# A change to a kernel

A Trainium2 kernel in Tile for eight cores. Each change is traced through the code before it is run; then its result is given, and at the end why.

## The inputs

From the reference program:

~~~python
D_MODEL = 1024
BATCH = 1
SEQ = 2048
DEPTH = 2
N_A_LAYERS = DEPTH // 2
N_B_LAYERS = DEPTH - N_A_LAYERS
CHUNK = 128
A_EXPAND = 2
A_WIDTH = A_EXPAND * D_MODEL
A_GROUPS = 16
A_GROUP_DIM = A_WIDTH // A_GROUPS
HEAD_DIM = 64
N_Q_HEADS = D_MODEL // HEAD_DIM
N_KV_HEADS = max(1, N_Q_HEADS // 8)
Q_PER_KV = N_Q_HEADS // N_KV_HEADS
B_WIDTH = N_Q_HEADS * HEAD_DIM
KV_WIDTH = N_KV_HEADS * HEAD_DIM
WINDOW = 128
ROPE_THETA = 10000.0
EPS = 1e-5
kernel_name = "yoco_gmlp_swa_sink_hybrid"
_drawn_inputs = setup_float32
def setup_float32(seed: int = 0) -> dict:
    key = jax.random.key(0)
    ks = jax.random.split(key, 20)
    f32 = jnp.float32
    nrm = lambda k, shp, sc: jax.random.normal(k, shp, f32) * sc
    return {
        "x": nrm(ks[0], (BATCH, SEQ, D_MODEL), 1.0),
        "a_norm_g": 1.0 + nrm(ks[1], (N_A_LAYERS, D_MODEL), 0.02),
        "a_w_in": nrm(ks[2], (N_A_LAYERS, D_MODEL, 3 * A_WIDTH), D_MODEL ** -0.5),
        "a_ln_g": 1.0 + nrm(ks[3], (N_A_LAYERS, A_WIDTH), 0.02),
        "a_ln_b": nrm(ks[4], (N_A_LAYERS, A_WIDTH), 0.02),
        "a_ws": nrm(ks[5], (N_A_LAYERS, A_GROUPS, CHUNK, CHUNK), 0.5 * CHUNK ** -0.5),
        "a_bs": 1.0 + nrm(ks[6], (N_A_LAYERS, A_GROUPS, CHUNK), 0.02),
        "a_w_out": nrm(ks[7], (N_A_LAYERS, A_WIDTH, D_MODEL), 0.5 * A_WIDTH ** -0.5),
        "kv_norm_g": 1.0 + nrm(ks[8], (D_MODEL,), 0.02),
        "w_kv": nrm(ks[9], (D_MODEL, 2 * KV_WIDTH), D_MODEL ** -0.5),
        "b_kv": nrm(ks[10], (2 * KV_WIDTH,), 0.02),
        "b_norm_g": 1.0 + nrm(ks[11], (N_B_LAYERS, D_MODEL), 0.02),
        "b_w_in": nrm(ks[12], (N_B_LAYERS, D_MODEL, 2 * B_WIDTH), D_MODEL ** -0.5),
        "b_bq": nrm(ks[13], (N_B_LAYERS, B_WIDTH), 0.02),
        "b_sinks": nrm(ks[14], (N_B_LAYERS, N_Q_HEADS), 1.0),
        "b_w_out": nrm(ks[15], (N_B_LAYERS, B_WIDTH, D_MODEL), B_WIDTH ** -0.5),
        "final_norm_g": 1.0 + nrm(ks[16], (D_MODEL,), 0.02),
    }
def setup_float32(seed=0):
    import zlib
    import numpy as np
    out = dict(_drawn_inputs(seed))
    spreads = {}
    factors = {'a_norm_g': 5.861,
     'a_ln_g': 8.0,
     'a_ln_b': 8.0,
     'a_bs': 8.0,
     'kv_norm_g': 8.0,
     'b_kv': 4.956,
     'b_norm_g': 8.0,
     'b_bq': 8.0,
     'b_sinks': 64.0,
     'final_norm_g': 8.179}
    for name, (base, spread) in spreads.items():
        noise = np.random.default_rng([zlib.crc32(name.encode()), seed]).standard_normal(out[name].shape)
        drawn = base * np.exp(spread * noise) if base else spread * noise
        out[name] = __import__('jax').numpy.asarray(drawn.astype(out[name].dtype))
    for name, factor in factors.items():
        out[name] = (out[name] * factor).astype(out[name].dtype)
    return out
def setup_inputs():
    return {k: jnp.asarray(v).astype(jnp.bfloat16) for k, v in setup_float32(0).items()}
~~~

## The kernel

This version passes the check below.

~~~python
import ml_dtypes
import numpy as np
from concourse import bass, mybir
from concourse.libnrt import PhysicalAddress, get_dma_mask_from_physical, logical_to_physical_core_id
BF = mybir.dt.bfloat16
F32 = mybir.dt.float32
ALU = mybir.AluOpType
ACT = mybir.ActivationFunctionType
AX = mybir.AxisListType
EPS = 1e-5
NEG = -1.0e30
def input_shard_spec():
    return {"x": (None, ("core_a", "core_b", "hbm"), None)}
def _tables():
    pos = np.arange(2048, dtype=np.float32)
    inv = (np.float32(10000.0) ** (-np.arange(0, 64, 2, dtype=np.float32) / np.float32(64))).astype(np.float32)
    ang = (pos[:, None] * inv[None, :]).astype(np.float32)
    cos, sin = np.cos(ang), np.sin(ang)
    t = np.concatenate([cos, cos, -sin, sin], axis=1).astype(np.float32)
    t = t.reshape(8, 2, 128, 128).transpose(0, 2, 1, 3).reshape(8, 128, 256)
    neg = np.zeros((8, 128, 1), np.float32)
    neg[0] = NEG / 64
    return np.ascontiguousarray(np.concatenate([t, neg], axis=2))
def _masks():
    p, f = np.arange(128)[:, None], np.arange(128)[None, :]
    mc, ml = (f >= p), (f <= p)
    m = np.concatenate([mc, ml], axis=1)
    return np.ascontiguousarray(m.astype(ml_dtypes.bfloat16))
def kernel(tc, ins, outs):
    with tc.manual_schedule(engines={mybir.EngineType.PE, mybir.EngineType.Activation, mybir.EngineType.DVE, mybir.EngineType.SP}):
        _kernel(tc, ins, outs)
def _kernel(tc, ins, outs):
    nc = tc.nc
    out = outs[0]
    table = nc.inline_tensor(_tables(), name="rope_table")
    eye_t = nc.inline_tensor(np.eye(128, dtype=ml_dtypes.bfloat16), name="eye_table")
    mask_t = nc.inline_tensor(_masks(), name="mask_table")
    with tc.tile_pool(name="const", bufs=1) as cp, tc.tile_pool(name="work", bufs=2) as wk, \
            tc.tile_pool(name="wts", bufs=13) as wp, \
            tc.tile_pool(name="ps", bufs=1, space=bass.MemoryType.PSUM) as pp:
        def bank(i, shape, dt=F32):
            return pp.tile(shape, dt, tag=f"b{i}", name=f"ps{i}")
        ident = cp.tile([128, 128], BF, name="ident")
        nc.scalar.dma_start(ident[:], eye_t[:, :])
        gla = cp.tile([8, 128], BF, name="gla")
        x = cp.tile([128, 2, 1024], BF, name="x")
        nc.sync.dma_start(x[:, 0, :], ins["x"][0, 0:128, :])
        nc.sync.dma_start(gla[:], ins["a_norm_g"][0].rearrange("(k p) -> k p", p=128))
        nc.sync.dma_start(x[:, 1, :], ins["x"][0, 128:256, :])
        wv = ins["a_w_in"][0].rearrange("(k p) n -> p k n", p=128)
        def wload(view, k0, n0, eng=nc.sync):
            t = wp.tile([128, 4, 512], BF, tag="w", name="w")
            eng.dma_start(t[:], view[:, k0:k0 + 4, n0:n0 + 512])
            return t
        def wload_rows(view, f0):
            t = wp.tile([128, 2, 1024], BF, tag="w", name="wr")
            nc.sync.dma_start(t[:], view[:, f0:f0 + 2, :])
            return t
        Wv = []
        for nb in range(2):
            Wv.append([wload(wv, k0, 2048 + nb * 512) for k0 in (0, 4)])
            if nb == 1:
                ws = cp.tile([128, 1, 2048], BF, name="ws", tag="T4a")
                nc.sync.dma_start_transpose(ws[:], ins["a_ws"][0].rearrange("g t s -> (g t) s"))
        masks = cp.tile([128, 256], BF, name="masks")
        mc4 = masks[:, 0:128].unsqueeze(1).to_broadcast([128, 4, 128])
        mc = masks[:, 0:128]
        gl = cp.tile([48, 128], BF, name="gl")
        nc.gpsimd.dma_start(gl[16:32, :], ins["a_ln_g"][0].rearrange("(k p) -> k p", p=128))
        nc.gpsimd.dma_start(gl[32:48, :], ins["a_ln_b"][0].rearrange("(k p) -> k p", p=128))
        nc.gpsimd.dma_start(gl[0:8, :], ins["b_norm_g"][0].rearrange("(k p) -> k p", p=128))
        nc.gpsimd.dma_start(gl[8:16, :], ins["kv_norm_g"][:].rearrange("(k p) -> k p", p=128))
        nc.gpsimd.dma_start(masks[:], mask_t[:, :])
        bqr = cp.tile([1, 1024], BF, name="bqr")
        nc.gpsimd.dma_start(bqr[:], ins["b_bq"][:])
        bkvr = cp.tile([1, 256], BF, name="bkvr")
        nc.gpsimd.dma_start(bkvr[:], ins["b_kv"][:].rearrange("(o n) -> o n", o=1))
        sk = cp.tile([128, 16], BF, name="sk")
        nc.gpsimd.dma_start(sk[:], ins["b_sinks"][0].partition_broadcast(128))
        tab = cp.tile([128, 257], F32, name="tab")
        pid = nc.gpsimd.partition_id()
        nc.gpsimd.dma_start(tab[:], table[bass.ds(pid, 1), :, :].rearrange("o p n -> (o p) n"))
        mhalf = cp.tile([128, 1], F32, name="mhalf")
        nc.vector.memset(mhalf[:], -0.5)
        ones = cp.tile([128, 512], BF, name="ones")
        nc.vector.memset(ones[:], 1.0)
        ones_f = cp.tile([128, 128], F32, name="ones_f")
        nc.vector.memset(ones_f[:], 1.0)
        warm = bank(7, [128, 512])
        act_table = cp.tile([128, 1], F32, name="act_table")
        nc.scalar.activation(act_table[:], mhalf[:], ACT.Silu)
        for _ in range(5):
            nc.tensor.matmul(warm[:], ones[:, 0:128], ones[:], start=True, stop=True)
        def pow_rs(dst, src, scale):
            t = wk.tile([128, 1], F32, tag="pw", name="pw")
            nc.vector.tensor_scalar(t[:], src, scale, EPS, ALU.mult, ALU.add)
            nc.gpsimd.tensor_tensor(dst, t[:], mhalf[:], ALU.pow)
        ga_ps = bank(6, [128, 8], BF)
        nc.tensor.transpose(ga_ps[:], gla[:], ident[0:8, 0:8])
        ag = cp.tile([128, 8], F32, name="ag")
        nc.vector.tensor_copy(ag[:], ga_ps[:])
        ident_f = cp.tile([128, 128], F32, name="ident_f")
        xT = cp.tile([128, 8, 256], BF, name="xT", tag="T4d")
        rx = cp.tile([128, 2], F32, name="rx")
        ssx = [wk.tile([128, 1], F32, tag="ss", name="ss") for c in range(2)]
        for c in range(2):
            junk = wk.tile([128, 1024], BF, tag="junk", name="junk", bufs=1)
            nc.scalar.activation(junk[:], x[:, c, :], ACT.Square, accum_out=ssx[c][:])
            for hh in range(2):
                tp = bank(c * 2 + hh, [128, 4, 128], BF)
                for k in range(4):
                    kk = hh * 4 + k
                    nc.tensor.transpose(tp[:, k, :], x[:, c, kk * 128:(kk + 1) * 128], ident[:])
                nc.vector.tensor_tensor(xT[:, hh * 4:hh * 4 + 4, c * 128:(c + 1) * 128], tp[:], ag[:, hh * 4:hh * 4 + 4].unsqueeze(2).to_broadcast([128, 4, 128]), ALU.mult)
        Wv += [[wload(wv, k0, 2048 + nb * 512, nc.scalar) for k0 in (0, 4)] for nb in (2, 3)]
        Wu, Wg = [], []
        for nb in range(4):
            Wg.append([wload(wv, k0, 4096 + nb * 512) for k0 in (0, 4)])
            Wu.append([wload(wv, k0, nb * 512) for k0 in (0, 4)])
            if nb == 0:
                bsb = cp.tile([128, 16, 128], BF, name="bsb", tag="gath1")
                nc.sync.dma_start(bsb[:].rearrange("p g t -> p (g t)"), ins["a_bs"][0].rearrange("g t -> (g t)").partition_broadcast(128))
        wov = ins["a_w_out"][0].rearrange("(k p) n -> p k n", p=128)
        Wo = [wload_rows(wov, f) for f in range(0, 16, 2)]
        wkv = cp.tile([128, 8, 256], BF, name="wkv")
        nc.sync.dma_start(wkv[:], ins["w_kv"][:].rearrange("(k p) n -> p k n", p=128))
        fg = cp.tile([128, 1024], BF, name="fg")
        nc.sync.dma_start(fg[:], ins["final_norm_g"][:].partition_broadcast(128))
        wbv = ins["b_w_in"][0].rearrange("(k p) n -> p k n", p=128)
        Wbq = [[wload(wbv, k0, nb * 512) for k0 in (0, 4)] for nb in range(2)]
        Wbg = [[wload(wbv, k0, 1024 + nb * 512) for k0 in (0, 4)] for nb in range(2)]
        wbo = ins["b_w_out"][0].rearrange("(k p) n -> p k n", p=128)
        Wbo = [wload_rows(wbo, f) for f in range(0, 8, 2)]
        vraw_ = cp.tile([128, 2, 2048], F32, name="vraw", tag="T16")
        vraw = [vraw_[:, c, :] for c in range(2)]
        vst = [cp.tile([128, 4, 6], F32, name=f"vst{c}") for c in range(2)]
        vh_ = cp.tile([128, 2, 2048], BF, name="vh", tag="T8b")
        vh = [vh_[:, c, :] for c in range(2)]
        wsT = cp.tile([128, 16, 128], BF, name="wsT", tag="T4b")
        Cc = cp.tile([128, 16, 128], F32, name="Cc", tag="T8a")
        rx2 = cp.tile([128, 2], F32, name="rx2")
        rb = cp.tile([128, 256], F32, name="rb")
        gt = cp.tile([128, 48], F32, name="gt")
        gt32 = cp.tile([128, 16], F32, name="gt32")
        def vblock(nb):
            pss = [bank(4 + c if nb == 0 else nb * 2 % 4 + c, [128, 512]) for c in range(2)]
            for kh in ((0, 8),) if nb else ((0, 4), (4, 8)):
                for c in range(2):
                    for k in range(*kh):
                        nc.tensor.matmul(pss[c][:], xT[:, k, c * 128:(c + 1) * 128], Wv[nb][k // 4][:, k % 4, :], start=(k == 0), stop=(k == 7))
            for c in range(2):
                nc.scalar.copy(vraw[c][:, nb * 512:(nb + 1) * 512], pss[c][:])
                nc.vector.bn_stats(vst[c][:, nb, :], pss[c][:])
        vblock(0)
        for c in range(2):
            pow_rs(rx[:, c:c + 1], ssx[c][:], 1.0 / 1024)
        nc.vector.tensor_copy(ident_f[:], ident[:])
        nc.vector.tensor_tensor(rx2[:], rx[:], rx[:], ALU.mult)
        dgs = []
        for c in range(2):
            dg = wk.tile([128, 128], F32, tag="dg", name="dg")
            nc.vector.tensor_scalar(dg[:], ident_f[:], rx[:, c:c + 1], None, ALU.mult)
            dgs.append(dg)
        vblock(1)
        rb_ps = bank(7, [128, 256])
        for c in range(2):
            nc.tensor.matmul(rb_ps[:, c * 128:(c + 1) * 128], ones_f[:], dgs[c][:], start=True, stop=True)
        nc.scalar.copy(rb[:], rb_ps[:])
        gt_ps = bank(6, [128, 48], BF)
        nc.tensor.transpose(gt_ps[:], gl[:], ident[0:48, 0:48])
        nc.vector.tensor_copy(gt[:], gt_ps[:])
        lng, lnb = gt[:, 16:32], gt[:, 32:48]
        nc.vector.tensor_scalar(gt32[:], gt[:, 0:16], 32.0, None, ALU.mult)
        bg, kvg = gt32[:, 0:8], gt32[:, 8:16]
        nc.vector.tensor_tensor(wsT[:], ws[:].rearrange("p o (g t) -> p (o g) t", g=16), mc.unsqueeze(1).to_broadcast([128, 16, 128]), ALU.mult)
        vblock(2)
        rss = {}
        def cc_mm(q):
            rs = bank(4 + q, [128, 4, 128])
            nc.tensor.matmul(rs[:].rearrange("p a b -> p (a b)"), ones[:, 0:128], wsT[:, q * 4:q * 4 + 4, :].rearrange("p a b -> p (a b)"), start=True, stop=True)
            rss[q] = rs
        def make_cc(q):
            for g in range(4):
                gi = q * 4 + g
                nc.scalar.activation(Cc[:, gi, :], rss[q][:, g, :], ACT.Copy, scale=lnb[:, gi:gi + 1])
            sl_ = slice(q * 4, q * 4 + 4)
            nc.gpsimd.tensor_tensor(Cc[:, sl_, :], Cc[:, sl_, :], bsb[:, sl_, :], ALU.add)
        vblock(3)
        for q in range(4):
            cc_mm(q)
        mv = cp.tile([128, 2, 2], F32, name="mv")
        for c in range(2):
            nc.vector.bn_aggr(mv[:, c, :], vst[c][:].rearrange("p a b -> p (a b)"))
        sv_ = cp.tile([128, 2], F32, name="sv_")
        nc.vector.tensor_tensor(sv_[:], mv[:, :, 1], rx2[:], ALU.mult)
        nc.vector.tensor_scalar(sv_[:], sv_[:], EPS, None, ALU.add)
        rv = cp.tile([128, 2], F32, name="rv")
        nc.gpsimd.tensor_tensor(rv[:], sv_[:], mhalf[:].to_broadcast([128, 2]), ALU.pow)
        sc_ = cp.tile([128, 2], F32, name="sc_")
        nm = cp.tile([128, 1], F32, name="nm")
        def make_vh():
            nc.vector.tensor_tensor(sc_[:], rv[:], rx[:], ALU.mult)
            nc.vector.tensor_scalar(nm[:], mv[:, 1, 0:1], sc_[:, 1:2], -1.0, ALU.mult, ALU.mult)
            nc.vector.tensor_scalar(vh[0][:], vraw[0][:], mv[:, 0, 0:1], sc_[:, 0:1], ALU.subtract, ALU.mult)
            nc.scalar.activation(vh[1][:], vraw[1][:], ACT.Identity, bias=nm[:], scale=sc_[:, 1:2])
        yT = cp.tile([128, 16, 256], BF, name="yT", tag="T8c")
        uss = {}
        LAG = 3
        for i in range(16 + LAG):
            if i < 16:
                nb, co = i // 4, (i % 4) * 128
                ps_u, ps_g = bank(i % 2, [128, 256]), bank(2 + i % 2, [128, 256])
                for k in range(8):
                    nc.tensor.matmul(ps_g[:], Wg[nb][k // 4][:, k % 4, co:co + 128], xT[:, k, :], start=(k == 0), stop=(k == 7))
                for k in range(8):
                    nc.tensor.matmul(ps_u[:], Wu[nb][k // 4][:, k % 4, co:co + 128], xT[:, k, :], start=(k == 0), stop=(k == 7))
                gs = wk.tile([128, 256], F32, tag="gs", name="gs")
                nc.vector.tensor_tensor(gs[:], ps_g[:], rb[:], ALU.mult)
                sl = wk.tile([128, 256], F32, tag="sl", name="sl")
                nc.scalar.activation(sl[:], gs[:], ACT.Silu)
                us = wk.tile([128, 256], F32, tag="us", name="us", bufs=4)
                nc.vector.tensor_tensor(us[:], ps_u[:], sl[:], ALU.mult)
                uss[i] = us
                if i == 0:
                    make_vh()
                if i < 4:
                    make_cc(i)
            m = i - LAG
            if m >= 0:
                ps_s = bank(4 + m % 4, [128, 256])
                for c in range(2):
                    nc.tensor.matmul(ps_s[:, c * 128:(c + 1) * 128], vh[c][:, m * 128:(m + 1) * 128], wsT[:, m, :], start=True, stop=True)
                s2 = wk.tile([128, 2, 128], F32, tag="s2", name="s2")
                nc.vector.scalar_tensor_tensor(s2[:], ps_s[:].rearrange("p (c t) -> p c t", c=2), lng[:, m:m + 1], Cc[:, m, :].unsqueeze(1).to_broadcast([128, 2, 128]), ALU.mult, ALU.add)
                s3 = wk.tile([128, 256], F32, tag="s3", name="s3", bufs=2)
                nc.gpsimd.tensor_tensor(s3[:], uss[m][:], rb[:], ALU.mult)
                nc.vector.tensor_tensor(yT[:, m, :], s2[:].rearrange("p c t -> p (c t)"), s3[:], ALU.mult)
        nc.scalar.activation(act_table[:], mhalf[:], ACT.Exp)
        mli = cp.tile([128, 128], mybir.dt.int32, name="mli")
        nc.vector.tensor_copy(mli[:], masks[:, 128:256])
        skn = cp.tile([128, 16], F32, name="skn")
        for n in range(2):
            for hf in range(2):
                nc.vector.tensor_scalar(skn[:, n * 8 + hf * 4:n * 8 + hf * 4 + 4], sk[:, n * 8:n * 8 + 8].rearrange("p (j h) -> p h j", h=2)[:, hf, :], -1.0, None, ALU.mult)
        khalo = [cp.tile([128, 256], BF, name=f"khalo{hf}") for hf in range(2)]
        for hf in range(2):
            rows = slice(64 - hf * 64, 128 - hf * 64)
            nc.vector.tensor_scalar(khalo[hf][rows, :], ones[rows, 0:256], tab[rows, 256:257], None, ALU.mult)
        fg32 = cp.tile([128, 1024], F32, name="fg32", tag="T4e")
        hres = [cp.tile([128, 1024], F32, name=f"hres{c}") for c in range(2)]
        hsp = cp.tile([128, 4, 1024], BF, name="hsp", tag="T8b")
        hhi, hlo = [hsp[:, c, :] for c in range(2)], [hsp[:, 2 + c, :] for c in range(2)]
        hTk_ = cp.tile([128, 2, 8, 128], BF, name="hTk", tag="T4a")
        hTb_ = cp.tile([128, 2, 8, 128], BF, name="hTb", tag="T4b")
        hTk, hTb = [hTk_[:, c] for c in range(2)], [hTb_[:, c] for c in range(2)]
        def rnorm32_part(n, ps, base, hr):
            ss = wk.tile([128, 1], F32, tag=f"ss{n}", name="ss")
            sl_ = slice(n * 512, n * 512 + 512)
            nc.vector.tensor_tensor(hr[:, sl_], ps[:], base[:, sl_], ALU.add)
            junk = wk.tile([128, 512], BF, tag="junk2", name="junk2")
            nc.scalar.activation(junk[:], hr[:, sl_], ACT.Square, accum_out=ss[:])
            return ss
        def rnorm32_end(dst, s_):
            t = wk.tile([128, 1], F32, tag="pw", name="pw")
            nc.vector.tensor_scalar(t[:], s_[0][:], s_[1][:], 1024 * EPS, ALU.add, ALU.add)
            nc.gpsimd.tensor_tensor(dst, t[:], mhalf[:], ALU.pow)
        def wa_mm(c, pss, f0, f1):
            for f in range(f0, f1):
                for n in range(2):
                    nc.tensor.matmul(pss[n][:], yT[:, f, c * 128:(c + 1) * 128], Wo[f // 2][:, f % 2, n * 512:(n + 1) * 512], start=(f == 0), stop=(f == 15))
        rhs_ = {}
        def hchain_a(c, pss):
            rhs_[c] = wk.tile([128, 1], F32, tag="rh", name="r")
            rnorm32_end(rhs_[c][:], [rnorm32_part(n, pss[n], x[:, c, :], hres[c]) for n in range(2)])
        def hchain_b(c):
            r = rhs_[c]
            for n in range(2):
                sl_ = slice(n * 512, n * 512 + 512)
                nc.scalar.activation(hhi[c][:, sl_], hres[c][:, sl_], ACT.Copy, scale=r[:])
                nc.vector.scalar_tensor_tensor(hlo[c][:, sl_], hres[c][:, sl_], r[:], hhi[c][:, sl_], ALU.mult, ALU.subtract)
        def transpose_h_pe(c):
            tps = []
            for q in range(2):
                tp = bank(q, [128, 4, 128])
                for k in range(4):
                    kk = (q * 4 + k) * 128
                    nc.tensor.matmul(tp[:, k, :], hhi[c][:, kk:kk + 128], ident[:], start=True, stop=False)
                    nc.tensor.matmul(tp[:, k, :], hlo[c][:, kk:kk + 128], ident[:], start=False, stop=True)
                tps.append(tp)
            return tps
        def hT_dve(dst, gn, tps, c, q):
            sl_ = slice(q * 4, q * 4 + 4)
            nc.vector.tensor_tensor(dst[c][:, sl_, :], tps[q][:], gn[:, sl_].unsqueeze(2).to_broadcast([128, 4, 128]), ALU.mult)
        def hTk_act(tps, c, q):
            for k in range(4):
                nc.scalar.activation(hTk[c][:, q * 4 + k, :], tps[q][:, k, :], ACT.Copy, scale=kvg[:, q * 4 + k:q * 4 + k + 1])
        kvb = [cp.tile([128, 384], BF, name=f"kvb{i}") for i in range(3)]
        def rope(dst_a, dst_b, ps, n, c):
            cosb = tab[:, c * 128:c * 128 + 64].unsqueeze(1).to_broadcast([128, n, 64])
            p3 = ps.rearrange("p (h d) -> p h d", d=64)
            b3 = dst_b.rearrange("p (h d) -> p h d", d=64)
            nc.vector.tensor_tensor(dst_a.rearrange("p (h d) -> p h d", d=64), p3, cosb, ALU.mult)
            for hf in range(2):
                s_ = tab[:, c * 128 + 64 + hf * 32:c * 128 + 96 + hf * 32].unsqueeze(1).to_broadcast([128, n, 32])
                nc.vector.tensor_tensor(b3[:, :, hf * 32:hf * 32 + 32], p3[:, :, (1 - hf) * 32:(2 - hf) * 32], s_, ALU.mult)
        krs = {}
        vf = [cp.tile([128, 128], F32, name=f"vf{c}") for c in range(2)]
        vd = [cp.tile([128, 128], BF, name=f"vd{c}") for c in range(2)]
        def v_diff(c):
            nc.gpsimd.tensor_tensor(vd[c][:], vf[c][:], kvb[c][:, 256:384], ALU.subtract)
        def kv_mm(c):
            ps = bank(2, [128, 256])
            for k in range(8):
                nc.tensor.matmul(ps[:], hTk[c][:, k, :], wkv[:, k, :], start=(k == 0), stop=False)
            nc.tensor.matmul(ps[:], ones[0:1, 0:128], bkvr[:], start=False, stop=True)
            nc.scalar.copy(kvb[1 + c][:, 256:384], ps[:, 128:256])
            nc.scalar.copy(vf[c][:], ps[:, 128:256])
            krs[c] = ps
        def k_rope(c):
            ps = krs[c]
            ra = wk.tile([128, 128], F32, tag="ka", name="ra")
            rb_ = wk.tile([128, 128], F32, tag="kb", name="rb_")
            rope(ra[:], rb_[:], ps[:, 0:128], 2, c)
            kr = wk.tile([128, 2, 2, 64], BF, tag="kr", name="kr")
            for d in range(2):
                nc.vector.tensor_tensor(kr[:, :, d, :], ra[:].rearrange("p (h d) -> p h d", d=64), rb_[:].rearrange("p (h d) -> p h d", d=64), ALU.add)
            krs[c] = kr
        def k_tr(c):
            tp = bank(3, [128, 2, 128], BF)
            for h in range(2):
                nc.tensor.transpose(tp[:, h, :], krs[c][:, h, :, :].rearrange("p a b -> p (a b)"), ident[:])
            nc.scalar.copy(kvb[1 + c][:, 0:256], tp[:].rearrange("p a b -> p (a b)"))
        sg_ = cp.tile([128, 2, 1024], F32, name="sg", tag="T8a")
        sg = [sg_[:, c] for c in range(2)]
        gps = {}
        def gate_parts(c, n):
            ps = bank(6 + n, [128, 512])
            gps[c, n] = ps
            for k in range(8):
                yield nc.tensor.matmul(ps[:], hTb[c][:, k, :], Wbg[n][k // 4][:, k % 4, :], start=(k == 0), stop=(k == 7))
            if (c, n) != (0, 1):
                gate_tanh(c, n)
        def gate_tanh(c, n):
            nc.scalar.activation(sg[c][:, n * 512:(n + 1) * 512], gps[c, n][:], ACT.Tanh, scale=0.5)
        def gate_end(c, n):
            sl_ = slice(n * 512, n * 512 + 512)
            nc.vector.scalar_tensor_tensor(sg[c][:, sl_], sg[c][:, sl_], 1.0, gps[c, n][:], ALU.add, ALU.mult)
        qT_ = cp.tile([128, 4, 4, 128], BF, name="qT", tag="T4c")
        qT = [[qT_[:, 2 * c + n] for n in range(2)] for c in range(2)]
        qrs = {}
        def q_parts(c, n, bk):
            ps = bank(bk, [128, 512])
            qrs[c, n] = ps
            for k in range(8):
                yield nc.tensor.matmul(ps[:], hTb[c][:, k, :], Wbq[n][k // 4][:, k % 4, :], start=(k == 0), stop=False)
            yield nc.tensor.matmul(ps[:], ones[0:1, 0:128], bqr[:, n * 512:(n + 1) * 512], start=False, stop=True)
        def q_mm(*args):
            for _ in q_parts(*args):
                pass
        def q_rope(c, n):
            ps = qrs[c, n]
            a = wk.tile([128, 512], F32, tag="qa", name="qa")
            b = wk.tile([128, 512], F32, tag="qb", name="qb")
            rope(a[:], b[:], ps[:], 8, c)
            qr = wk.tile([128, 512], BF, tag="qr", name="qr")
            nc.gpsimd.tensor_tensor(qr[:], a[:], b[:], ALU.add)
            qrs[c, n] = qr
        def q_tr(c, n, bk, evac=nc.scalar.copy):
            tp = bank(bk, [128, 4, 128], BF)
            for j in range(4):
                nc.tensor.transpose(tp[:, j, :], qrs[c, n][:, j * 128:(j + 1) * 128], ident[:])
            if c == 1:
                evac(qT[c][n][:], tp[:])
            else:
                for hf in range(2):
                    rows = slice(hf * 64, hf * 64 + 64)
                    evac(qT0[hf][n][rows], tp[rows])
        yy = cp.tile([128, 4, 1024], BF, name="yy", tag="T8c")
        yB = [yy[:, c] for c in range(2)]
        qT0 = [qT[0], [yy[:, 2, n * 512:(n + 1) * 512].rearrange("p (j t) -> p j t", j=4) for n in range(2)]]
        nc.gpsimd.memset(qT_[64:128, 0:2], 1.0)
        nc.gpsimd.memset(yy[0:64, 2], 1.0)
        units = [(c, n, hf) for c in (1, 0) for n in range(2) for hf in range(2)]
        st = {}
        def hs(t, n, hf):
            return t[:, n * 512:(n + 1) * 512].rearrange("p (j h d) -> p h j d", h=2, d=64)[:, hf, :, :]
        def scores(u):
            c, n, hf = units[u]
            prev, cur = kvb[c], kvb[c + 1]
            rows = slice(hf * 64, hf * 64 + 64)
            b0 = u % 2 * 2
            pps, cps = bank(b0, [128, 4, 128]), bank(b0 + 1, [128, 4, 128])
            for j in range(4):
                if c == 0:
                    nc.tensor.matmul(pps[:, j, :], qT0[hf][n][:, j, :], khalo[hf][:, n * 128:(n + 1) * 128], start=True, stop=True)
                else:
                    nc.tensor.matmul(pps[:, j, :], qT[c][n][rows, j, :], prev[rows, n * 128:(n + 1) * 128], start=True, stop=True)
            qc = qT[1][n] if c else qT0[hf][n]
            for j in range(4):
                nc.tensor.matmul(cps[:, j, :], qc[rows, j, :], cur[rows, n * 128:(n + 1) * 128], start=True, stop=True)
            st[u] = dict(pps=pps, cps=cps)
        def select(u):
            s = st[u]
            nc.vector.copy_predicated(s["pps"][:], mli[:].unsqueeze(1).to_broadcast([128, 4, 128]), s["cps"][:])
        def rowmax(u):
            s = st[u]
            s["mx"] = wk.tile([128, 4], F32, tag="mx", name="mx")
            nc.vector.reduce_max(s["mx"][:], s["pps"][:], AX.X)
        def negmax(u):
            c, n, hf = units[u]
            s = st[u]
            s0 = n * 8 + hf * 4
            nb = wk.tile([128, 4], F32, tag="nb", name="nb")
            nc.vector.scalar_tensor_tensor(nb[:], s["mx"][:], -0.125, skn[:, s0:s0 + 4], ALU.mult, ALU.min)
            es = wk.tile([128, 4], F32, tag="es", name="es")
            nc.gpsimd.tensor_tensor(es[:], nb[:], skn[:, s0:s0 + 4], ALU.subtract)
            s["nb"], s["es"] = nb, es
        def exps(u):
            c, n, hf = units[u]
            s = st[u]
            P = wk.tile([128, 4, 128], BF, tag="P", name="P")
            dn = wk.tile([128, 4], F32, tag="dn", name="dn")
            for j in range(4):
                nc.scalar.activation(P[:, j, :], s["pps"][:, j, :], ACT.Exp, bias=s["nb"][:, j:j + 1], scale=0.125, accum_out=dn[:, j:j + 1])
            nc.scalar.activation(s["es"][:], s["es"][:], ACT.Exp)
            den = wk.tile([128, 4], F32, tag="den", name="den")
            nc.gpsimd.tensor_tensor(den[:], dn[:], s["es"][:], ALU.add)
            s["P"], s["den"] = P, den
        def p_tr(u, bk=4, evac=nc.scalar.copy):
            c, n, hf = units[u]
            s = st[u]
            tp = bank(bk, [128, 4, 128], BF)
            for j in range(4):
                nc.tensor.transpose(tp[:, j, :], s["P"][:, j, :], ident[:])
            pr = wk.tile([128, 4, 128], BF, tag="pr", name="pr")
            evac(pr[:], tp[:])
            s["pr"] = pr
        def recip(u):
            c, n, hf = units[u]
            s = st[u]
            den = s["den"]
            nc.vector.reciprocal(den[:], den[:])
            sd = wk.tile([128, 4, 64], F32, tag="sd", name="sd")
            nc.gpsimd.tensor_tensor(sd[:], hs(sg[c], n, hf), den[:].unsqueeze(2).to_broadcast([128, 4, 64]), ALU.mult)
            s["sd"] = sd
        def pmask(u):
            s = st[u]
            pr = s["pr"]
            pTc = wk.tile([128, 4, 128], BF, tag="pTc", name="pTc")
            nc.vector.tensor_tensor(pTc[:], pr[:], mc4, ALU.mult)
            s["pTc"] = pTc
        def pv(u, bk=5):
            c, n, hf = units[u]
            s = st[u]
            vp = kvb[c][:, 256 + n * 64:256 + n * 64 + 64]
            vc = vd[c][:, n * 64:n * 64 + 64]
            o = bank(bk, [128, 4, 64])
            for j in range(4):
                nc.tensor.matmul(o[:, j, :], s["pr"][:, j, :], vp, start=True, stop=False)
                nc.tensor.matmul(o[:, j, :], s["pTc"][:, j, :], vc, start=False, stop=True)
            s["o"] = o
        def y_out(u):
            c, n, hf = units[u]
            s = st[u]
            nc.vector.scalar_tensor_tensor(hs(yB[c], n, hf), s["o"][:], 0.5, s["sd"][:], ALU.mult, ALU.mult)
        yBT = [yy[:, 2 + c].rearrange("p (k r) -> p k r", k=8) for c in range(2)]
        fo_ = cp.tile([128, 2, 1024], BF, name="fo", tag="T4d")
        fo = [fo_[:, c] for c in range(2)]
        def y_tr(c, ns, bk, evac=nc.scalar.copy):
            tp = bank(bk, [128, 4 * len(ns), 128], BF)
            for k in range(4 * len(ns)):
                kk = (ns[0] * 4 + k) * 128
                nc.tensor.transpose(tp[:, k, :], yB[c][:, kk:kk + 128], ident[:])
            evac(yBT[c][:, ns[0] * 4:ns[0] * 4 + 4 * len(ns), :], tp[:])
        def wb_parts(c, n, ps, k0, k1):
            for k in range(k0, k1):
                yield nc.tensor.matmul(ps[:], yBT[c][:, k, :], Wbo[k // 2][:, k % 2, n * 512:(n + 1) * 512], start=(k == 0), stop=(k == 7))
        def wb_mm(*args):
            for _ in wb_parts(*args):
                pass
        fin = {}
        def final_part(c, i, ps, lo, w):
            if i == 0:
                fin[c] = [wk.tile([128, 1024], F32, tag="h2", name="h2", bufs=1), wk.tile([128, 1], F32, tag="rh", name="r"), []]
            h2, r, sums = fin[c]
            nc.vector.tensor_tensor(h2[:, lo:lo + w], ps, hres[c][:, lo:lo + w], ALU.add)
        def final_sq(c, i, lo, w, dve=False):
            h2, r, sums = fin[c]
            ss = wk.tile([128, 1], F32, tag=f"ss{i}", name="ss")
            junk = wk.tile([128, 512], BF, tag="junk2", name="junk2")
            if dve:
                nc.vector.scalar_tensor_tensor(junk[:, 0:w], h2[:, lo:lo + w], 1.0, h2[:, lo:lo + w], ALU.mult, ALU.mult, accum_out=ss[:])
            else:
                nc.scalar.activation(junk[:, 0:w], h2[:, lo:lo + w], ACT.Square, accum_out=ss[:])
            sums.append(ss)
        def final_eps(c):
            s0 = fin[c][2][0]
            nc.vector.tensor_scalar(s0[:], s0[:], 1024 * EPS, None, ALU.add)
        def final_r(c):
            h2, r, sums = fin[c]
            if len(sums) == 2:
                rnorm32_end(r[:], sums)
            else:
                t = wk.tile([128, 1], F32, tag="pw", name="pw")
                nc.vector.tensor_scalar(t[:], sums[2][:], sums[1][:], sums[0][:], ALU.add, ALU.add)
                nc.gpsimd.tensor_tensor(r[:], t[:], mhalf[:], ALU.pow)
        h2gs = {}
        def final_gain(c):
            h2g = wk.tile([128, 512], F32, tag="h2g", name="h2g", bufs=1)
            nc.gpsimd.tensor_tensor(h2g[:], fin[c][0][:, 0:512], fg32[:, 0:512], ALU.mult)
            h2gs[c] = h2g
        def final_b(c):
            h2, r, _ = fin[c]
            if c in h2gs:
                nc.scalar.activation(fo[c][:, 0:512], h2gs[c][:], ACT.Copy, scale=r[:])
            for n in range(1 if c in h2gs else 0, 2):
                sl_ = slice(n * 512, n * 512 + 512)
                nc.vector.scalar_tensor_tensor(fo[c][:, sl_], h2[:, sl_], r[:], fg32[:, sl_], ALU.mult, ALU.mult)
        gath = [cp.tile([128, 8, 1024], BF, name=f"gath{c}", tag=["T16", "gath1"][c]) for c in range(2)]
        with tc.collective(replica_groups=[list(range(8))], shared_outs=[kvb[0][:], gath[0][:], gath[1][:]], sems=10) as cc:
            def send_halo():
                for arm in tc.SwitchCoreId([mybir.EngineType.Pool], n=512):
                    rank = arm.logical % 8
                    nxt = logical_to_physical_core_id(arm.logical - rank + (rank + 1) % 8, arm.node_id_4)
                    pa = PhysicalAddress.from_phys(nxt, node_id=arm.node_id_4)
                    mask = get_dma_mask_from_physical(arm.pa.phys, nxt)
                    cc.remote_dma(kvb[0][:], kvb[2][:], remote_sem=cc.sems[0], pid=pa.pnc, routing_id=pa.rid, dma_engine_mask=mask)
                    prv = logical_to_physical_core_id(arm.logical - rank + (rank + 7) % 8, arm.node_id_4)
                    cc.wait_inc(cc.sems[0], bin(get_dma_mask_from_physical(prv, arm.pa.phys)).count("1"), acquire=[kvb[0][:]])
            def store(c, parts, local):
                for arm in tc.SwitchCoreId([mybir.EngineType.Pool, mybir.EngineType.SP], n=512):
                    rank = arm.logical % 8
                    dstc = logical_to_physical_core_id(arm.logical - rank, arm.node_id_4)
                    if rank == 0:
                        nc.sync.dma_start(out[0, c * 128:(c + 1) * 128, :], fo[c][:])
                        tot = 0
                        for r in range(1, 8):
                            sp = logical_to_physical_core_id(arm.logical + r, arm.node_id_4)
                            tot += bin(get_dma_mask_from_physical(sp, dstc)).count("1")
                        dv = out[0].rearrange("(r c p) n -> c p r n", r=8, c=2)[c]
                        for s, n0, n1 in parts:
                            cc.wait_inc(cc.sems[s], tot, acquire=[gath[c][:, :, n0:n1]])
                            nc.sync.dma_start(dv[:, 1:8, n0:n1], gath[c][:, 1:8, n0:n1])
                    else:
                        pa = PhysicalAddress.from_phys(dstc, node_id=arm.node_id_4)
                        mask = get_dma_mask_from_physical(arm.pa.phys, dstc)
                        for s, n0, n1 in parts:
                            cc.remote_dma(gath[c][:, rank, n0:n1], fo[c][:, n0:n1], remote_sem=cc.sems[s], pid=pa.pnc, routing_id=pa.rid, dma_engine_mask=mask, local_sem=local)
                        if c == 0:
                            cc.wait_inc(local, 8 * bin(mask).count("1"), acquire_for_writing=[fo_[:]], block_collective=True)
            def ps2(b0):
                return [bank(b0 + n, [128, 512]) for n in range(2)]
            p1 = [bank(0, [128, 512]), bank(2, [128, 512])]
            wa_mm(1, p1, 0, 16)
            nc.scalar.activation(fg32[:], fg[:], ACT.Copy, scale=32.0)
            hchain_a(1, p1)
            hchain_b(1)
            p0 = ps2(4)
            wa_mm(0, p0, 0, 13)
            tps = transpose_h_pe(1)
            for q in range(2):
                hT_dve(hTb, bg, tps, 1, q)
                hTk_act(tps, 1, q)
            wa_mm(0, p0, 13, 16)
            hchain_a(0, p0)
            q_mm(1, 0, 6)
            q_rope(1, 0)
            kv_mm(1)
            hchain_b(0)
            k_rope(1)
            q_mm(1, 1, 5)
            tps = transpose_h_pe(0)
            hT_dve(hTk, kvg, tps, 0, 0)
            hTk_act(tps, 0, 1)
            q_rope(1, 1)
            q_tr(1, 0, 4)
            k_tr(1)
            send_halo()
            queue = [gate_parts(1, 0), gate_parts(1, 1), q_parts(0, 0, 6), q_parts(0, 1, 4), gate_parts(0, 0), gate_parts(0, 1)]
            def fill(count):
                for _ in range(count):
                    while queue:
                        try:
                            next(queue[0])
                            break
                        except StopIteration:
                            queue.pop(0)
            def fill_end():
                for _ in queue.pop(0):
                    pass
            fill(4)
            kv_mm(0)
            hT_dve(hTb, bg, tps, 0, 0)
            k_rope(0)
            hT_dve(hTb, bg, tps, 0, 1)
            v_diff(1)
            v_diff(0)
            fill_end()
            fill(4)
            k_tr(0)
            gate_end(1, 0)
            fill(2)
            scores(0)
            scores(1)
            select(0)
            select(1)
            rowmax(0)
            negmax(0)
            rowmax(1)
            negmax(1)
            fill_end()
            q_tr(1, 1, 5)
            exps(0)
            exps(1)
            fill_end()
            gate_end(1, 1)
            q_rope(0, 0)
            wbp = {}
            def wb1(n, k0):
                if k0 == 0:
                    wbp[1, n] = bank(6 if n == 0 else 1, [128, 512])
                wb_mm(1, n, wbp[1, n], k0, k0 + 4)
            V = nc.vector.tensor_copy
            for a in range(2, 7):
                if a == 2:
                    fill(2)
                scores(a)
                p_tr(a - 2, {2: 5, 3: 7}.get(a, 4))
                if a == 6:
                    wb1(0, 0)
                if a == 5:
                    fill(1)
                    y_tr(1, (0,), 6)
                if a >= 3:
                    pv(a - 3)
                select(a)
                recip(a - 2)
                rowmax(a)
                if a >= 3:
                    y_out(a - 3)
                negmax(a)
                pmask(a - 2)
                exps(a)
                if a == 2:
                    fill_end()
                    for hf in range(2):
                        rows = slice(hf * 64, hf * 64 + 64)
                        nc.gpsimd.tensor_copy(khalo[hf][rows, :], kvb[0][rows, 0:256])
                    q_tr(0, 0, 5, V)
                elif a == 3:
                    fill_end()
                    q_rope(0, 1)
                elif a == 4:
                    fill(6)
                    q_tr(0, 1, 5)
                    gate_end(0, 0)
                elif a == 5:
                    fill_end()
            scores(7)
            gate_tanh(0, 1)
            select(7)
            y_tr(1, (1,), 4, V)
            p_tr(5, 5)
            rowmax(7)
            negmax(7)
            exps(7)
            pv(4, 4)
            recip(5)
            gate_end(0, 1)
            p_tr(6, 0, V)
            wb1(0, 4)
            y_out(4)
            pmask(5)
            pmask(6)
            recip(6)
            wb1(1, 0)
            p_tr(7)
            pv(5)
            recip(7)
            final_part(1, 0, wbp[1, 0][:], 0, 512)
            final_sq(1, 0, 0, 512)
            y_out(5)
            wb1(1, 4)
            y_tr(0, (0,), 5)
            pv(6, 3)
            pmask(7)
            final_part(1, 1, wbp[1, 1][:], 512, 512)
            final_sq(1, 1, 512, 512, True)
            final_r(1)
            pv(7, 2)
            y_out(6)
            wbp[0] = [bank(0, [128, 512]), bank(1, [128, 256]), bank(4, [128, 256])]
            def wb_quarter(q, k0, k1):
                ps = wbp[0][1 + q][:]
                for k in range(k0, k1):
                    nc.tensor.matmul(ps, yBT[0][:, k, :], Wbo[k // 2][:, k % 2, 512 + q * 256:768 + q * 256], start=(k == 0), stop=(k == 7))
                return ps
            wb_mm(0, 0, wbp[0][0], 0, 4)
            y_out(7)
            final_b(1)
            y_tr(0, (1,), 3)
            for q in range(2):
                wb_quarter(q, 0, 4)
            store(1, [(1 + q, q * 256, q * 256 + 256) for q in range(4)], cc.sems[9])
            wb_mm(0, 0, wbp[0][0], 4, 8)
            final_part(0, 0, wbp[0][0][:], 0, 512)
            final_sq(0, 0, 0, 512)
            final_gain(0)
            for q in range(2):
                final_part(0, 1 + q, wb_quarter(q, 4, 8), 512 + q * 256, 256)
                if q == 1:
                    final_eps(0)
                final_sq(0, 1 + q, 512 + q * 256, 256, q == 1)
            final_r(0)
            final_b(0)
            store(0, [(5 + q, q * 256, q * 256 + 256) for q in range(4)], cc.sems[9])
~~~

## The check

Each version is built for the chip and then run in the instruction-level simulator with its race detector on. The run must end, and the outputs must be finite and agree with the reference within bounds. A version can fail by a data race, a semaphore race, a deadlock, NaN or inf, wrong values, a read of memory that it has not written, or a refusal by the build. The simulator fills memory that was never written with NaN and refuses most reads of bytes that still belong to an earlier tile. Tile gives a tile its slot at its first write; tiles of one tag take their slots in the order in which the code first writes them, while other ready work may be reordered; a deadlock over slots is found when the kernel is built.

## Change 1, to the kernel above

~~~diff
--- before.py
+++ after.py
@@ -479,31 +479,26 @@
             for _ in wb_parts(*args):
                 pass
         fin = {}
+        h2_ = cp.tile([128, 1025], F32, name="h2")
+        nc.gpsimd.memset(h2_[:, 1024:1025], (1024 * EPS) ** 0.5)
         def final_part(c, i, ps, lo, w):
             if i == 0:
-                fin[c] = [wk.tile([128, 1024], F32, tag="h2", name="h2", bufs=1), wk.tile([128, 1], F32, tag="rh", name="r"), []]
+                fin[c] = [h2_, wk.tile([128, 1], F32, tag="rh", name="r"), []]
             h2, r, sums = fin[c]
             nc.vector.tensor_tensor(h2[:, lo:lo + w], ps, hres[c][:, lo:lo + w], ALU.add)
         def final_sq(c, i, lo, w, dve=False):
             h2, r, sums = fin[c]
             ss = wk.tile([128, 1], F32, tag=f"ss{i}", name="ss")
-            junk = wk.tile([128, 512], BF, tag="junk2", name="junk2")
+            junk = wk.tile([128, 768], BF, tag="junk3", name="junk3")
             if dve:
+                w += 1
                 nc.vector.scalar_tensor_tensor(junk[:, 0:w], h2[:, lo:lo + w], 1.0, h2[:, lo:lo + w], ALU.mult, ALU.mult, accum_out=ss[:])
             else:
                 nc.scalar.activation(junk[:, 0:w], h2[:, lo:lo + w], ACT.Square, accum_out=ss[:])
             sums.append(ss)
-        def final_eps(c):
-            s0 = fin[c][2][0]
-            nc.vector.tensor_scalar(s0[:], s0[:], 1024 * EPS, None, ALU.add)
         def final_r(c):
             h2, r, sums = fin[c]
-            if len(sums) == 2:
-                rnorm32_end(r[:], sums)
-            else:
-                t = wk.tile([128, 1], F32, tag="pw", name="pw")
-                nc.vector.tensor_scalar(t[:], sums[2][:], sums[1][:], sums[0][:], ALU.add, ALU.add)
-                nc.gpsimd.tensor_tensor(r[:], t[:], mhalf[:], ALU.pow)
+            nc.gpsimd.scalar_tensor_tensor(r[:], sums[1][:], sums[0][:], mhalf[:], ALU.add, ALU.pow)
         h2gs = {}
         def final_gain(c):
             h2g = wk.tile([128, 512], F32, tag="h2g", name="h2g", bufs=1)
@@ -684,6 +679,7 @@
             y_tr(0, (0,), 5)
             pv(6, 3)
             pmask(7)
+            final_gain(1)
             final_part(1, 1, wbp[1, 1][:], 512, 512)
             final_sq(1, 1, 512, 512, True)
             final_r(1)
@@ -704,13 +700,11 @@
             store(1, [(1 + q, q * 256, q * 256 + 256) for q in range(4)], cc.sems[9])
             wb_mm(0, 0, wbp[0][0], 4, 8)
             final_part(0, 0, wbp[0][0][:], 0, 512)
-            final_sq(0, 0, 0, 512)
             final_gain(0)
-            for q in range(2):
-                final_part(0, 1 + q, wb_quarter(q, 4, 8), 512 + q * 256, 256)
-                if q == 1:
-                    final_eps(0)
-                final_sq(0, 1 + q, 512 + q * 256, 256, q == 1)
+            final_part(0, 1, wb_quarter(0, 4, 8), 512, 256)
+            final_sq(0, 0, 0, 768)
+            final_part(0, 2, wb_quarter(1, 4, 8), 768, 256)
+            final_sq(0, 1, 768, 256, True)
             final_r(0)
             final_b(0)
             store(0, [(5 + q, q * 256, q * 256 + 256) for q in range(4)], cc.sems[9])
~~~

### Trace

1. Hunks in order.
 - `h2_` becomes a `cp` tile, [128, 1025] F32, its column 1024 set by a `nc.gpsimd.memset`. The `wk` tag `h2` (bufs=1) goes.
 - `final_sq` writes junk under the new tag `junk3`, [128, 768] BF, two slots. With `dve` the width grows by one.
 - `final_eps` goes. `final_r` becomes one `nc.gpsimd.scalar_tensor_tensor`.
 - `final_gain(1)` is added before `final_part(1, 1, ...)`, touching tag `h2g` (bufs=1).
 - The tail for c=0 now has two sums: ACT over 0:768 and DVE over 768:1024 plus one. Tag `ss2` goes. PSUM banks 0, 1 and 4 and all semaphores stay.

2. Space: does it still fit? Growth is near 3 KiB, so bytes per partition are added, rounding each tile to 32.
 - `cp` up to `fg`: ident 256, gla 256, x 4096, T4a 4096, masks 512, gl 256, bqr 2048, bkvr 512, sk 32, tab 1056, mhalf 32, ones 1024, ones_f 512, act_table 32, ag 32, ident_f 512, T4d 4096, rx 32, gath1 16384, wkv 4096, fg 2048: 41920.
 - `cp` after that: T16 16384, vst 192, T8b 8192, T4b 4096, T8a 8192, rx2 32, rb 1024, gt 192, gt32 64, mv/sv_/rv/sc_/nm 160, T8c 8192, mli 512, skn 64, khalo 1024, T4e 4096, hres 8192, kvb 2304, vf 1024, vd 512, T4c 4096, h2 4128: 72672. The `cp` total is 114592.
 - `wts`: 13 × 4096 = 53248.
 - `wk`: pw 64, ss 64, junk 2048, dg 1024, gs 2048, sl 2048, us 4096, s2 2048, s3 2048, ss0 and ss1 128, junk2 2048, rh 64, ka 1024, kb 1024, kr 1024, qa 4096, qb 4096, qr 2048, mx/nb/es/dn/den 320, P 2048, pr 2048, sd 2048, pTc 2048, h2g 2048, junk3 3072: 44672.
 - Sum: 212512. The Trainium skill's SBUF page leaves about 208 KiB (212992 B) after the DMA scratch. The margin is a few hundred bytes. It fits on this count, though any unseen small reservation could break it.

3. Is column 1024 written before it is read? `nc.gpsimd.memset(h2_[:, 1024:1025], ...)` stands at the definition, ahead of every `final_sq`. `final_part` writes `lo:lo + w` with at most 768 + 256 = 1024, so the constant survives both c. The DVE reader is ordered behind the Pool memset by the tile's tracked dependence.

4. Index runs.
 - c=1: `final_sq(1, 0, 0, 512)` reads 0:512. `final_sq(1, 1, 512, 512, True)` has w = 513, reads 512:1025 and writes junk 0:513 of 768.
 - c=0: `final_sq(0, 0, 0, 768)` fills junk exactly. `final_sq(0, 1, 768, 256, True)` reads 768:1025. All 1024 columns are squared once, and column 1024 once.
 In bounds, with full coverage.

5. Value of r. The constant squared is 1024·EPS = 0.01024. The DVE accumulator holds its part plus 0.01024. `final_r` computes (sums[1] + sums[0]) pow mhalf, i.e. (Σ + 1024·EPS)^-0.5. The old c=1 form added 1024·EPS in `rnorm32_end`; the old c=0 form added it in `final_eps`. With `scale=32.0` in fg32 the result matches. Junk stays BF16 while `ss` is F32, so the accumulated value is not narrowed.

6. Operands of the new Pool instruction. in0 is sums[1] [128,1], the scalar is sums[0] [128,1], in1 is mhalf [128,1], and out is r: all F32, all SBUF. No PSUM is touched, which is the rule for GpSimd. Is `scalar_tensor_tensor` with pow available on Pool? The Trainium skill does not say. Printed lines use `ALU.pow` on Pool through `tensor_tensor`, and `scalar_tensor_tensor` on DVE; the combination is unshown. This remains a build risk, not a finding.

7. Is h2 of c=1 overwritten too early now that one tile serves both c? Its readers are `final_sq(1, ...)`, Pool `final_gain(1)`, and the DVE `scalar_tensor_tensor` over 512:1024 in `final_b(1)`. All precede `final_part(0, 0, ...)` in the code. The first c=0 write covers 0:512, whose late reader is Pool; the write-after-read is on one tile, so a wait is drawn. The writes of 512:768 and 768:1024 follow `final_b(1)` on DVE, likewise as tracked accesses. Losing the pool release therefore loses no ordering.

8. `final_gain(1)`: `fin[1][0][:, 0:512]` was written by `final_part(1, 0, ...)`, and `fg32` by the ACT copy before `hchain_a(1, p1)`. `final_b(1)` now finds c in h2gs: ACT writes fo[1] 0:512 and DVE writes n = 1. Both halves of fo[1] exist before `store(1, ...)`, whose sends cover 0:1024 in four quarters. Does an fo write meet xT, which shares T4d? The last xT reads are in the i = 15 trip, long before.

9. h2g has one slot. The first tile's reader is ACT in `final_b(1)`; the second is first written in `final_gain(0)`, after `store(1)`. Could this form a cycle? ACT's `final_b(1)` needs Pool's `final_gain(1)` and `final_r(1)`, which need DVE and ACT sums for c=1, all issued earlier. Pool's `final_gain(0)` then waits on ACT `final_b(1)` and DVE `final_part(0, 0)`. Nothing earlier waits on `final_gain(0)`. The Pool `cc.wait_inc(local, ...)` is in the c == 0 store, after it. No cycle.

10. Other slots. `junk3` is written four times, alternating ACT and DVE; the third reuses the first slot after its own writer, with no other reader. `ss0` and `ss1` each have two slots: two uses in `hchain_a`, then c=1 and c=0, with every earlier reader already past. `rh` takes rhs_[1], rhs_[0], fin[1], fin[0] in that order; the rhs_ readers sit in `hchain_b`.

11. PE and PSUM in the tail. `wb_quarter(0, 4, 8)` and `wb_quarter(1, 4, 8)` run in the former order on banks 1 and 4. ACT `final_sq(0, 0, 0, 768)` reads only SBUF and waits for `final_part(0, 1)` on DVE, which precedes it in code. `final_part(0, 2)` has i = 2, so it does not rebuild fin[0]. No new bank sharing arises.

12. Quadrants: the DVE square reads h2_ twice, both inputs starting at partition 0, so the two-input hang condition in the Trainium skill's VectorE page is not met.

13. Weighing: no ordering, index or value fault was found. Remaining risks are the small margin and the Pool `scalar_tensor_tensor` with pow, both H. The riskiest new access is the read of column 1024; `nc.gpsimd.memset(h2_[:, 1024:1025], ...)` closes it. The forecast is a pass.

Verdict before the run: it passes the check (chance of passing: 77 in 100).

### Result

The version was refused by the build.

~~~text
ValueError: I-2780: Engine Pool is invalid for TensorScalarPtr instruction. Must be DVE. A scalar_tensor_tensor runs only on the Vector engine (DVE), and the compiler refuses the program. Use nc.vector.scalar_tensor_tensor
~~~

## Trying a fix

The build reports engine Pool as invalid for a `TensorScalarPtr` instruction, raised by a `scalar_tensor_tensor`. The failing version has one such line on Pool: the line in `final_r` that computes `(sums[1] + sums[0])` pow `mhalf`. The change set it off by replacing the separate sum and Pool power with that call. Every other printed `scalar_tensor_tensor` is on `nc.vector`, so no second line has this slip. Step 6 left this combination as a build risk; the message settles it. A repair has to supply the same sum and power in forms the engine accepts. Two `nc.gpsimd.tensor_tensor` calls do so: the kernel already uses this form on Pool with `ALU.add` and with `ALU.pow`. Moving the fused call to DVE as the message suggests would rest on `ALU.pow` there, which no printed line shows.

~~~diff
--- before.py
+++ after.py
@@ -499,5 +499,6 @@
         def final_r(c):
             h2, r, sums = fin[c]
-            nc.gpsimd.scalar_tensor_tensor(r[:], sums[1][:], sums[0][:], mhalf[:], ALU.add, ALU.pow)
+            nc.gpsimd.tensor_tensor(r[:], sums[1][:], sums[0][:], ALU.add)
+            nc.gpsimd.tensor_tensor(r[:], r[:], mhalf[:], ALU.pow)
         h2gs = {}
         def final_gain(c):
~~~

Both new lines use Pool forms the passing kernel already built. The sum goes into `r` and is raised in place; each Q7 core reads only the partitions it wrote, and Tile tracks the dependence. No tile, slot, bank or semaphore is added, so the count in step 2 keeps its margin. That margin and a second fault hidden by the refusal are the remaining risks; the column of 1024·EPS and the slot order recount correctly, so a pass is likely. Chance of passing: 86 in 100.

The patched version passed the check.

The run confirms that the build takes an add and a power on Pool as two `tensor_tensor` calls, and that the tiles counted in step 2 fit; the patched version was not run on a chip. The patch cures the fault, giving up only the fusion into one instruction. The add could instead stand on DVE, as in `rnorm32_end`. "The column of 1024·EPS" is false: column 1024 holds its square root, and squaring gives 1024·EPS.

## Why change 1 failed

The rule comes from the build's message: a `scalar_tensor_tensor` runs only on the Vector engine, whatever its ALU operations. Operand shapes, dtypes, memory and values play no part. Before the change, `rnorm32_end` and the longer branch of `final_r` did the adds on DVE with `tensor_scalar` and gave Pool only the power, as a `tensor_tensor`. The version is refused at build, so no program exists.

The trace in hindsight. Step 6 reached the right instruction and asked the right question: "Is `scalar_tensor_tensor` with pow available on Pool?" It then called this "a build risk, not a finding", and step 13 forecast a pass over it. It noted that the combination is unshown but gave that too little weight. The printed code pointed to a refusal: every `scalar_tensor_tensor` in the passing kernel is on `nc.vector`, while every Pool compute instruction is a `tensor_tensor`, `memset` or `tensor_copy`. That pattern is evidence, not proof; the message supplies the rule.

The other suspicion, the small margin of step 2, was not a fault. The recount gives the same 212512 B, and the patched version passes with the larger tiles `h2_` and `junk3` kept.

To carry over. When a change moves or fuses work into an instruction on another engine, check that this instruction form, not only its ALU operation, is allowed there. On this build a `scalar_tensor_tensor` is accepted on the Vector engine and refused on Pool.
